# A change to a kernel

A Trainium2 kernel in Tile for eight cores. Each change is traced through the code before it is run; then its result is given, and at the end why.

## The inputs

From the reference program:

~~~python
D_MODEL = 1024
BATCH = 1
SEQ = 1024
DEPTH = 1
HEAD_DIM = 64
A_Q_HEADS = 8
A_KV_HEADS = 2
B_HEADS = 8
D_MIX = (A_Q_HEADS + B_HEADS) * HEAD_DIM
A_Q_W = A_Q_HEADS * HEAD_DIM
A_KV_W = A_KV_HEADS * HEAD_DIM
B_W = B_HEADS * HEAD_DIM
D_IN = A_Q_W + 2 * A_KV_W + 3 * B_W
WINDOW = 128
BLOCK = 128
ROT_DIMS = HEAD_DIM // 4
ROPE_THETA = 500000.0
GRID_W = 64
NA_ROWS_MAX = 8
NA_COLS = 16
N_EXPERTS = 32
TOP_K = 4
D_FF = 1024
SWIGLU_LIMIT = 7.0
SWIGLU_ALPHA = 1.702
MOE_BLOCK = 128
EPS = 1e-5
NEG = -1e30
kernel_name = "hybrid_swa_natten_moe_adaln"
_first_inputs = setup_float32
_narrow_inputs = setup_float32
_drawn_inputs = setup_float32
def setup_float32(seed: int = 0) -> dict:
    key = jax.random.key(0)
    ks = jax.random.split(key, 20)
    f32 = jnp.float32
    nrm = lambda k, shape, sc: jax.random.normal(k, shape, f32) * sc
    return {
        "x": nrm(ks[0], (BATCH, SEQ, D_MODEL), 1.0),
        "c": nrm(ks[1], (BATCH, D_MODEL), 1.0),
        "w_ada": nrm(ks[2], (DEPTH, D_MODEL, 6 * D_MODEL), D_MODEL ** -0.5),
        "b_ada": nrm(ks[3], (DEPTH, 6 * D_MODEL), 0.02),
        "w_in": nrm(ks[4], (DEPTH, D_MODEL, D_IN), D_MODEL ** -0.5),
        "sink": nrm(ks[5], (DEPTH, A_Q_HEADS), 1.0),
        "rpb": nrm(ks[6], (DEPTH, B_HEADS, 2 * NA_ROWS_MAX - 1, 2 * NA_COLS - 1), 0.5),
        "g_out_a": 1.0 + nrm(ks[7], (DEPTH, A_Q_W), 0.02),
        "g_out_b": 1.0 + nrm(ks[8], (DEPTH, B_W), 0.02),
        "w_out": nrm(ks[9], (DEPTH, D_MIX, D_MODEL), D_MIX ** -0.5),
        "w_router": nrm(ks[10], (DEPTH, D_MODEL, N_EXPERTS), D_MODEL ** -0.5),
        "b_router": nrm(ks[11], (DEPTH, N_EXPERTS), 0.01),
        "w_gate_up": nrm(ks[12], (DEPTH, N_EXPERTS, D_MODEL, 2 * D_FF), D_MODEL ** -0.5),
        "b_gate_up": nrm(ks[13], (DEPTH, N_EXPERTS, 2 * D_FF), 0.01),
        "w_down": nrm(ks[14], (DEPTH, N_EXPERTS, D_FF, D_MODEL), D_FF ** -0.5),
        "b_down": nrm(ks[15], (DEPTH, N_EXPERTS, D_MODEL), 0.01),
        "g_final": 1.0 + nrm(ks[16], (D_MODEL,), 0.02),
    }
def setup_float32(seed=0):
    import zlib
    import numpy as np
    out = dict(_first_inputs(seed))
    spreads = {}
    factors = {}
    for name, (base, spread) in spreads.items():
        noise = np.random.default_rng([zlib.crc32(name.encode()), seed]).standard_normal(out[name].shape)
        drawn = base * np.exp(spread * noise) if base else spread * noise
        out[name] = __import__('jax').numpy.asarray(drawn.astype(out[name].dtype))
    for name, factor in factors.items():
        out[name] = (out[name] * factor).astype(out[name].dtype)
    return out
def setup_float32(seed=0):
    out = dict(_narrow_inputs(seed))
    wider = {'sink': 6.69,
     'g_out_a': 3.14,
     'g_out_b': 3.15,
     'b_gate_up': 12.0,
     'b_down': 12.0,
     'g_final': 3.26}
    for name, times in wider.items():
        mean = out[name].mean()
        out[name] = (mean + times * (out[name] - mean)).astype(out[name].dtype)
    return out
def setup_float32(seed=0):
    import zlib
    import numpy as np
    out = dict(_drawn_inputs(seed))
    spreads = {}
    factors = {}
    for name, (base, spread) in spreads.items():
        noise = np.random.default_rng([zlib.crc32(name.encode()), seed]).standard_normal(out[name].shape)
        drawn = base * np.exp(spread * noise) if base else spread * noise
        out[name] = __import__('jax').numpy.asarray(drawn.astype(out[name].dtype))
    for name, factor in factors.items():
        out[name] = (out[name] * factor).astype(out[name].dtype)
    return out
def setup_inputs():
    return {k: jnp.asarray(v).astype(jnp.bfloat16) for k, v in setup_float32(0).items()}
~~~

## The kernel

This version passes the check below. Parts that the changes do not touch are left out, as marked.

~~~python
import numpy as np
import ml_dtypes
import concourse.bass as bass
import concourse.tile as tile
from concourse import mybir
from concourse.kernels.custom_comms.mesh import tile_mesh_allgather_device, tile_mesh_alltoall_device
BF = mybir.dt.bfloat16
F32 = mybir.dt.float32
ALU = mybir.AluOpType
ACTF = mybir.ActivationFunctionType
AX = mybir.AxisListType
RG = [list(range(8))]
NEG = -1e30
P = 128
# ... lines 15 to 20 left out
FP16 = mybir.dt.float16
I32 = mybir.dt.int32
U32 = mybir.dt.uint32
ET = mybir.EngineType
def consts_np():
# ... lines 26 to 28 left out
    cs, sn = np.cos(ang).astype(np.float32), np.sin(ang).astype(np.float32)
# ... lines 30 to 32 left out
    maskA = np.zeros((128, 384), np.float32)
    maskA[:, 0:128] = np.where(k >= q, 0, NEG)
    maskA[:, 256:384] = np.where(k <= q, 0, NEG)
    qq = np.arange(64)
    cst = np.clip(qq - 8, 0, 48)
    D = np.zeros((32, 64, 64), np.float32)
    for kk in range(64):
        for qv in range(64):
            if cst[qv] <= kk < cst[qv] + 16:
                D[kk - qv + 15, kk, qv] = 1.0
# ... lines 43 to 54 stand in the diff
    iota64 = np.tile(np.arange(64, dtype=np.float32), (128, 1))
    rpack = np.concatenate([tokid, trash, iota16, iota64], axis=1)
    R = np.zeros((32, 2, 8, 128), np.float32)
# ... lines 58 to 60 left out
    return (np.ascontiguousarray(f32pack), np.ascontiguousarray(bfpack),
            np.ascontiguousarray(D.reshape(32, 4096).astype(ml_dtypes.bfloat16)),
            np.ascontiguousarray(rpack), np.ascontiguousarray(rpack.astype(np.float16)), np.ascontiguousarray(R.reshape(32, 2048).astype(np.float16)))
# ... lines 64 to 69 left out
def colrow(nc, s, out, col, n):
    for h in range(0, n, 4):
# ... lines 72 to 74 left out
        nc.scalar.copy(out=out[:, h * P:(h + 4) * P], in_=gp[:].rearrange("p a b -> p (a b)"))
def phase_attention(tc, ins, s):
    nc = tc.nc
    cp, wp, ps, big = s.cp, s.wa, s.ps, s.big
    pid = s.pid
    ld, ld2 = nc.sync, nc.scalar
    f32p, bfp, Dt, rpk, rpk16, Rk = consts_np()
    wada = big.tile([P, 8, 6, P], BF, name="wada")
    hT = big.tile([P, 8, 1024], BF, name="hT")
    wqkv = big.tile([P, 8, 384], BF, name="wqkv")
# ... lines 85 to 93 stand in the diff
    Dm = big.tile([P, 4096], BF, name="Dm")
    c8 = cp.tile([8, P], BF, name="c8")
    ld2.dma_start(out=c8[:], in_=ins["c"][0, :].rearrange("(a p) -> a p", p=P))
    cf_t = nc.inline_tensor(f32p, name="cf_tab")
# ... lines 98 to 105 stand in the diff
    nc.scalar.activation(out=ct[:], in_=c8[:], func=ACTF.Exp, scale=-1.0)
    chain = []
    def paced(d, lag):
        if len(chain) >= lag:
            tc.add_manual_dep(d.ins, chain[-lag].ins.name, mybir.DependencyInfo(mybir.DependencyClass.Sync, mybir.DependencyReason.DATA), reason="pace")
        chain.append(d)
    wa_v = ins["w_ada"][0].rearrange("(k p) (s c) -> p k s c", p=P, s=6)
    def load_ada(sec):
        paced(ld.dma_start(out=wada[:, :, sec, :], in_=wa_v[:, :, sec, bass.ds(pid * P, P)]), 3)
# ... lines 115 to 118 left out
    for j in range(8):
        if j % 2 == 0:
            xt = big.tile([P, 2, 1024], BF, name=f"xt{j // 2}", tag=f"xt{j // 2}")
        paced(ld.dma_start(out=xt[:, j % 2, :], in_=ins["x"][0, j * P:(j + 1) * P, :]), 3)
        xts.append(xt[:, j % 2, :])
    win = ins["w_in"]
    kvh = pid // 4
    offs = [pid * 64, pid * 64 + 768, kvh * 64 + 512, pid * 64 + 1280, kvh * 64 + 640, pid * 64 + 1792]
    for g, o_ in enumerate(offs):
# ... lines 128 to 139 stand in the diff
    ld.dma_start(out=gouts[0:4, :], in_=ins["g_out_a"][0, :].rearrange("(a p) -> a p", p=P))
    ld.dma_start(out=gouts[4:8, :], in_=ins["g_out_b"][0, :].rearrange("(a p) -> a p", p=P))
    for sec in range(2, 6):
# ... lines 143 to 164 stand in the diff
    nc.vector.reciprocal(ct2[:], ct1[:])
    ca = wp.tile([8, P], F32, name="ca")
    nc.vector.tensor_mul(ca[:], ct2[:], c8[:])
    cps = ps.tile([P, 8], F32, name="cps", tag="mm")
    nc.tensor.transpose(cps[:], ca[:], identf[0:8, 0:8])
# ... lines 170 to 172 left out
    mod = cp.tile([P, 48], F32, name="mod")
# ... lines 174 to 187 left out
    def mod_use(h):
        s0, s1 = secs[h]
        sl = slice(8 * s0, 8 * s1)
# ... lines 191 to 197 left out
    for j in range(8):
        xt = xts[j]
        tp = ps.tile([P, 8, P], BF, name="tp", tag="tp")
# ... lines 201 to 212 left out
    s.mod, s.sc1 = mod, sc1
# ... lines 214 to 228 left out
    nc.scalar.copy(out=rowb[:], in_=rbp[:])
    gmb = big.tile([P, 1024], F32, name="gmb", tag="xt0")
    scb = big.tile([P, 1024], F32, name="scb", tag="xt1")
    shb = big.tile([P, 1024], F32, name="shb", tag="xt2")
    gT = cp.tile([P, 8], F32, name="gT")
    wr = Dm[:, 3072:3584].bitcast(F32).rearrange("p (k c) -> p k c", k=8)
    wrf = Dm[:, 3584:4096].bitcast(F32).rearrange("p (k c) -> p k c", k=8)
    br = cp.tile([P, 32], F32, name="br")
    def mod_rows():
        mod_use(1)
        nc.vector.tensor_scalar(out=mod[:, 32:40], in0=mod[:, 32:40], scalar1=1.0, scalar2=None, op0=ALU.add)
        mtp = ps.tile([32, P], F32, name="mtp", tag="tp")
        nc.tensor.transpose(mtp[:], mod[:, 16:48], identf)
        mts = big.tile([32, P], F32, name="mts")
# ... lines 243 to 256 stand in the diff
        for half in range(2):
            tb = ps.tile([P, 32, 16], F32, name="tb", tag="mm")
            for kk in range(32):
                for h in range(2):
                    nc.tensor.matmul(tb[64 * h:64 * h + 64, kk, 0:15], lhsT=Dv[:, half * 32 + kk, :], rhs=rpbT[:, :], start=True, stop=True)
            dst0 = T2b[0:64, :].rearrange("p (o k) -> p k o", k=64)
            nc.vector.tensor_scalar(out=dst0[:, half * 32:half * 32 + 32, :], in0=tb[0:64, :, 0:15], scalar1=8.0, scalar2=None, op0=ALU.mult)
# ... lines 264 to 271 stand in the diff
            nc.tensor.matmul(pj[:], lhsT=hT[:, k, j * P:(j + 1) * P], rhs=wq2[:, k, :], start=(k == 0), stop=(k == 7))
        nc.vector.scalar_tensor_tensor(out=qkv[:, j, :], in0=pj[:], scalar=rs[:, j:j + 1], in1=rowb[:], op0=ALU.mult, op1=ALU.add)
        xr = qkv[:, j, 0:256].rearrange("p (g c) -> p g c", g=2)
        t1 = wp.tile([P, 2, 16], F32, name="t1", tag="t1")
        t2 = wp.tile([P, 2, 16], F32, name="t2", tag="t2")
        nc.vector.tensor_mul(t1[:], xr[:, :, 0:16], rope[:, j:j + 1, 0:16].to_broadcast([P, 2, 16]))
        nc.vector.tensor_mul(t2[:, :, 0:8], xr[:, :, 8:16], rope[:, j:j + 1, 16:24].to_broadcast([P, 2, 8]))
        nc.vector.tensor_mul(t2[:, :, 8:16], xr[:, :, 0:8], rope[:, j:j + 1, 24:32].to_broadcast([P, 2, 8]))
        nc.vector.tensor_add(xr[:, :, 0:16], t1[:], t2[:])
    def qk_t(j):
        tq = ps.tile([P, 2, P], BF, name="tq", tag="tp")
# ... lines 283 to 302 stand in the diff
            Sb = SbA[actr[0] % 3]
# ... lines 304 to 357 stand in the diff
             ((A, 6), 7), ((A, 7), 7), ((B, 5), 7), ((B, 6), 7), ((B, 7), 7)]
    q_s, q_x, q_o = [u for u in units], [], []
    tail_x = [True]
    left = [8, 8]
    done_t = -1
    def unit_step():
        nonlocal q_s, q_x, q_o
        if q_s and q_s[0][1] <= done_t:
# ... lines 366 to 381 left out
    for step in range(40):
        if step < 8:
            proj(step)
            if step == 1:
                bias_tables()
            if step == 3:
                mod_part(1)
# ... lines 389 to 412 stand in the diff
    ta = big.tile([P, 1024], F32, name="ta")
    x2 = cp.tile([P, 1024], F32, name="x2")
    s2 = cp.tile([P, 2], F32, name="s2")
    xT = Dm[:, 0:2048].bitcast(F32).rearrange("p (k c) -> p k c", k=8)
    z = big.tile([P, 1024], F32, name="z", tag="xt3")
    for br_ in range(2):
        tp = ps.tile([P, 4, P], BF, name="tp", tag="tp")
        for g in range(4):
            nc.tensor.transpose(tp[:, g, :], orx[br_][:, 2 * g:2 * g + 2, :].rearrange("p r c -> p (r c)"), ident)
# ... lines 422 to 425 left out
    for br_ in range(2):
        for n in range(2):
            sl = slice(n * 512, (n + 1) * 512)
# ... lines 429 to 441 left out
    for n in range(2):
# ... lines 443 to 445 left out
        if n == 0:
            nc.scalar.copy(out=xT[:, 0:4, :], in_=xp[:])
        else:
            nc.vector.tensor_copy(out=xT[:, 4:8, :], in_=xp[:])
    s.x2 = x2
    nc.vector.tensor_mul(z[:, 512:1024], x2[:, 512:1024], scb[:, 512:1024])
    s2s = cp.tile([P, 1], F32, name="s2s")
    nc.gpsimd.tensor_add(s2s[:], s2[:, 0:1], s2[:, 1:2])
    r2 = cp.tile([P, 1], F32, name="r2")
    rsq(nc, wp, s, r2[:], s2s[:], 1.0 / 1024, 1e-5, 1)
# ... lines 456 to 462 stand in the diff
        nc.vector.scalar_tensor_tensor(out=h2[:, sl], in0=z[:, sl], scalar=r2[:], in1=shb[:, sl], op0=ALU.mult, op1=ALU.add)
    h2_half(0)
    L = cp.tile([P, 32], F32, name="L")
    nc.vector.scalar_tensor_tensor(out=L[:], in0=lg[:], scalar=r2[:], in1=br[:], op0=ALU.mult, op1=ALU.add)
# ... lines 467 to 469 left out
    nc.vector.tensor_scalar(out=nv[:], in0=v8[:, 0:1], scalar1=-1.0, scalar2=None, op0=ALU.mult)
# ... lines 471 to 475 left out
    nc.vector.scalar_tensor_tensor(out=gm[:], in0=L[:], scalar=v8[:, 3:4], in1=eL[:], op0=ALU.is_ge, op1=ALU.mult, accum_out=gs[:])
    gr = cp.tile([P, 1], F32, name="gr")
    nc.vector.reciprocal(gr[:], gs[:])
    G = cp.tile([P, 32], F32, name="G")
    nc.vector.tensor_scalar(out=G[:], in0=gm[:], scalar1=gr[:], scalar2=None, op0=ALU.mult)
    tile_mesh_allgather_device(tc, s.Ga[:], G[:], "R p e -> S p R e", replica_groups=RG)
# ... lines 482 to 500 stand in the diff
    Gl = rp.tile([P, 8, 8], F32, name="Gl")
    nc.vector.tensor_copy(out=Gl[:], in_=s.Ga[:, :, bass.ds((s.pid_dve // 2) * 8, 8)])
    Mb = rp.tile([P, 8, 8], BF, name="Mb")
    nc.vector.tensor_scalar(out=Mb[:], in0=Gl[:], scalar1=0.0, scalar2=None, op0=ALU.is_gt)
    pp = ps.tile([P, 8, 8], F32, name="posp", tag="mm")
    nc.tensor.matmul(pp[:], lhsT=s.U, rhs=Mb[:], start=True, stop=False)
    for j in range(7):
        nc.tensor.matmul(pp[:, j + 1:8, :], lhsT=s.ones[:], rhs=Mb[:, j:j + 1, :].to_broadcast([P, 7 - j, 8]), start=False, stop=(j == 6))
    cps = ps.tile([P, 8], F32, name="cntp", tag="mm")
# ... lines 510 to 529 left out
    def counts():
        cnt = rp.tile([P, 8], F32, name="cnt")
        nc.vector.tensor_copy(out=cnt[:], in_=cps[:])
        cnti = cp.tile([1, 32], I32, name="cnti")
        nc.vector.tensor_copy(out=cnti[:, 0:8], in_=cnt[0:1, :])
        nc.vector.tensor_scalar(out=cnti[:, 8:16], in0=cnt[0:1, :], scalar1=1.0, scalar2=512.0, op0=ALU.max, op1=ALU.min)
        c5 = rp.tile([1, 8], F32, name="c5")
        nc.vector.tensor_scalar(out=c5[:], in0=cnt[0:1, :], scalar1=-512.0, scalar2=1.0, op0=ALU.add, op1=ALU.max)
        nc.vector.tensor_scalar(out=cnti[:, 18:26], in0=c5[:], scalar1=512.0, scalar2=None, op0=ALU.min)
        nc.vector.tensor_reduce(out=cnti[:, 16:17], in_=cnt[0:1, 0:3], axis=AX.X, op=ALU.max)
        nc.vector.tensor_reduce(out=cnti[:, 17:18], in_=cnt[0:1, 3:8], axis=AX.X, op=ALU.max)
        ivd = rp.tile([P, 8, 8], F32, name="ivd")
        nc.vector.tensor_tensor(out=ivd[:], in0=s.rpk[:, 0:8].unsqueeze(1).to_broadcast([P, 8, 8]), in1=cnt[:].unsqueeze(2).to_broadcast([P, 8, 8]), op=ALU.is_ge)
        s.cnti, s.ivd = cnti, ivd
    s.counts = counts
def route_part(tc, s, e0, e1, hi=0, mid=None):
    nc = tc.nc
    ps, rp = s.ps, s.rp
    ne = e1 - e0
# ... lines 549 to 573 left out
def phase_moe(tc, ins, s):
    nc = tc.nc
    cp, ps, mp = s.cp, s.ps, s.mp
    bgT = s.bgT
    xgb = s.xgb
    xgT, hid = s.xgT, s.hid
# ... lines 580 to 582 left out
    cs, ns, mxs = [], [], []
    def vals():
        why = "counts of 0/1 masks over 1024 tokens, clamped where they size an access"
        for out, lo, hi, mn, mx in ((cs, 0, 8, 0, 1024), (ns, 8, 16, 1, 512), (mxs, 16, 18, 0, 1024)):
            _, v = nc.values_load_multi_w_load_instructions(s.cnti[0:1, lo:hi], engs, min_val=mn, max_val=mx, skip_runtime_bounds_check_because=why)
# ... lines 588 to 590 left out
    def nest(c, lo, hi, base, fn):
        if lo >= hi:
            return
        with tc.If(c > base + P * lo):
# ... lines 595 to 601 stand in the diff
            col = seg * 4 + ch
            nc.gpsimd.indirect_dma_start(out=b[:], out_offset=None, in_=s.h2all[:, :], in_offset=bass.IndirectOffsetOnAxis(ap=s.idx[:, e, col:col + 1], axis=0), bounds_check=1151, oob_is_err=True)
        return one
    def gather_all(e):
        if e < 8:
            g = gather(e, 0)
            g(0)
            nest(cs[e], 1, 4, 0, g)
    def transp(e, seg):
        def one(ch):
            b = buf(e, seg, ch)
            tp = ps.tile([P, 8, P], BF, name="tp", tag="tp")
            for k in range(8):
                nc.tensor.transpose(tp[:, k, :], b[:, k * P:(k + 1) * P], s.ident)
            nc.vector.tensor_copy(out=xgT[e % 2][:, :, ch * P:(ch + 1) * P], in_=tp[:])
        return one
# ... lines 618 to 624 left out
        for i, eng in enumerate((nc.tensor, nc.scalar, nc.vector)):
# ... lines 626 to 643 left out
    def down(e, seg):
        wgu, wd = s.w(e)
        def one(ch):
            H = hid[e % 2]
            col = seg * 4 + ch
            y = s.wm.tile([P, 1024], BF, name="y", tag="y")
            for n in range(2):
                py = ps.tile([P, 512], F32, name="py", tag="o")
                for m in range(4):
                    nc.tensor.matmul(py[:], lhsT=H[:, m, ch * P:(ch + 1) * P], rhs=wd[:, m, n * 512:(n + 1) * 512], start=(m == 0), stop=(m == 3))
                nc.scalar.mul(out=y[:, n * 512:(n + 1) * 512], in_=py[:], mul=s.gsl[:, e, col:col + 1])
            sc = nc.gpsimd.indirect_dma_start(out=s.part[:, :], out_offset=bass.IndirectOffsetOnAxis(ap=s.idx[:, e, col:col + 1], axis=0), in_=y[:], in_offset=None, compute_op=ALU.add)
            if seg == 0:
                for o_ in scat.setdefault(e, []):
                    tc.declare_no_dep(sc.ins, o_.ins, reason="disjoint rows")
                scat[e].append(sc)
        return one
    route_part(tc, s, 0, 2, mid=vals)
# ... lines 662 to 685 stand in the diff
        ffn(0, ns[0])
        for e in range(8):
            if e + 1 < 8:
# ... lines 689 to 694 stand in the diff
            if e == 2:
                second(0, 3, mxs[0])
        second(3, 8, mxs[1])
    return run
# ... lines 699 to 720 stand in the diff
    st = s.big.tile([P, 1], F32, name="st")
    nc.gpsimd.tensor_add(st[:], s3[:, 0:1], s3[:, 1:2])
    r32 = s.big.tile([P, 1], F32, name="r32")
    rsq(nc, s.big, s, r32[:], st[:], 1.0 / 1024, 1e-5, 1)
# ... lines 725 to 731 stand in the diff
            eng = nc.sync if h == 0 else nc.scalar
            eng.dma_start(out=outs[0][0, h * 512:(h + 1) * 512, n * 512:(n + 1) * 512].rearrange("(r p) n -> p r n", p=P), in_=fall[:, n, 4 * h:4 * h + 4, :])
def kernel(tc, ins, outs):
    nc = tc.nc
    s = K()
    s.pid = nc.sync.partition_id()
    s.pid_dve = nc.vector.partition_id()
    s.h2all = nc.dram_tensor("h2all", [1152, 1024], BF)
    s.part = nc.dram_tensor("part", [1152, 1024], BF)
    half = s.pid % 2
    with tc.manual_schedule(engines={ET.PE, ET.Activation, ET.DVE, ET.Pool}), tc.sbuf_pool(name="cp", bufs=1) as cp, tc.psum_pool(name="ps", bufs=2) as ps, tc.sbuf_pool(name="we", bufs=1) as we:
# ... lines 743 to 751 stand in the diff
            wgu = pool.tile([P, 8, 1024], BF, name=f"wgu{e}", tag=f"wgu{slot}")
            wd = pool.tile([P, 4, 1024], BF, name=f"wd{e}", tag=f"wd{slot}")
            pieces = []
            for gm in range(2):
                for kh in range(4):
                    pieces.append((wgu[:, 2 * kh:2 * kh + 2, gm * 512:(gm + 1) * 512], ins["w_gate_up"][0, e, 256 * kh:256 * kh + 256, bass.ds(half * 512 + gm * 1024, 512)].rearrange("(k p) n -> p k n", p=P)))
            for kh in range(4):
                pieces.append((wd[:, kh:kh + 1, :], ins["w_down"][0, e, bass.ds(half * 512 + kh * 128, 128), :].rearrange("(k p) n -> p k n", p=P)))
            for o_, i_ in pieces:
                d = nc.sync.dma_start(out=o_, in_=i_)
                if len(prev) >= 3:
                    tc.add_manual_dep(d.ins, prev[-3].ins.name, mybir.DependencyInfo(mybir.DependencyClass.Sync, mybir.DependencyReason.DATA), reason="pace")
                prev.append(d)
            wt[e] = (wgu, wd)
        s.w = lambda e: wt[e]
        s.Ga = cp.tile([P, 8, 32], F32, name="Ga")
        ones = cp.tile([P, P], BF, name="ones")
        nc.gpsimd.memset(ones[:], 1.0)
        s.ones = ones
        s.mhalf = cp.tile([P, 8], F32, name="mhalf")
        nc.gpsimd.memset(s.mhalf[:], -0.5)
# ... lines 773 to 780 stand in the diff
        def late_loads():
            for gm in range(2):
                for e in range(8):
# ... lines 784 to 790 stand in the diff
                nc.sync.dma_start(out=s.part[384 * j:384 * j + 384, :].rearrange("(p a) (b n) -> p (a b) n", p=P, b=2), in_=zz[:].unsqueeze(1).to_broadcast([P, 6, 512]))
            nc.sync.dma_start(out=s.h2all[1024:1152, :].rearrange("p (b n) -> p b n", b=2), in_=zz[:].unsqueeze(1).to_broadcast([P, 2, 512]))
            load_w(0, we, 0)
            load_w(1, we, 1)
        s.late_loads = late_loads
        def bias_gu():
            for gm in range(2):
                bp = s.ps.tile([P, 32], BF, name="bp", tag="tp")
                nc.tensor.transpose(bp[:], brs[gm][:], s.ident[0:32, 0:32])
                nc.vector.tensor_copy(out=s.bgT[:, gm, :], in_=bp[:])
        s.bias_gu = bias_gu
        with tc.sbuf_pool(name="biga", bufs=1) as big, tc.sbuf_pool(name="wa", bufs=2) as wa:
            s.wa = wa
            s.big = big
            phase_attention(tc, ins, s)
        with tc.sbuf_pool(name="wl", bufs=1, reuse_waits="tile") as wl, tc.sbuf_pool(name="mp", bufs=1, reuse_waits="tile") as mp:
            s.mp = mp
            for e in range(2, 5):
                load_w(e, wl, e)
            s.xgb = [mp.tile([P, 1024], BF, name=f"xgb{i}") for i in range(8)]
            s.tmp = [[mp.tile([P, 512], BF, name=f"{nm}{i}") for i in range(2)] for nm in ("g", "u", "t")]
            for t in s.tmp[1] + s.tmp[2]:
                nc.scalar.copy(out=t[:], in_=s.h2[:, 0:512])
            xgT = [mp.tile([P, 8, 512], BF, name=f"xgT{i}") for i in range(2)]
            hid = [mp.tile([P, 4, 512], BF, name=f"hid{i}") for i in range(2)]
            s.xgT, s.hid = xgT, hid
            with tc.sbuf_pool(name="rp", bufs=1, reuse_waits="tile") as rp:
                s.rp = rp
                s.Rk = rp.tile([32, 2048], FP16, name="Rk")
                nc.sync.dma_start(out=s.Rk[:], in_=nc.inline_tensor(Rk, name="rk_tab")[:])
                route_common(tc, s)
# ... lines 822 to 832 stand in the diff
~~~

## The check

Each version is built for the chip and then run in the instruction-level simulator with its race detector on. The run must end, and the outputs must be finite and agree with the reference within bounds. A version can fail by a data race, a semaphore race, a deadlock, NaN or inf, wrong values, a read of memory that it has not written, or a refusal by the build. The simulator fills memory that was never written with NaN and refuses most reads of bytes that still belong to an earlier tile. Tile gives a tile its slot at its first write; tiles of one tag take their slots in the order in which the code first writes them, while other ready work may be reordered; a deadlock over slots is found when the kernel is built.

## Change 1, to the kernel above

~~~diff
--- before.py
+++ after.py
@@ -43,12 +43,10 @@
             else:
                 D[31, kk, qv] = 1.0
     ident = np.eye(128, dtype=np.float32)
-    sh1 = (q == k + 64).astype(np.float32)
-    sh2 = (q == k - 64).astype(np.float32)
     U = (q < k).astype(np.float32)
     tokid = (np.arange(8)[None, :] * 128 + np.arange(128)[:, None]).astype(np.float32)
     f32pack = np.concatenate([ident, rope], axis=1)
-    bfpack = np.concatenate([ident, maskA, sh1, sh2, U], axis=1).astype(ml_dtypes.bfloat16)
+    bfpack = np.concatenate([ident, U, maskA], axis=1).astype(ml_dtypes.bfloat16)
     slot = tokid.copy()
     trash = 1024 + np.arange(128, dtype=np.float32)[:, None]
     iota16 = np.tile(np.arange(16, dtype=np.float32), (128, 1))
@@ -85,9 +83,8 @@
     wq2 = big.tile([P, 8, 384], BF, name="wq2")
     qkv = big.tile([P, 8, 384], BF, name="qkv")
     qkT = big.tile([P, 2, 1024], BF, name="qkT")
-    vsh = big.tile([P, 7, 64], BF, name="vsh")
     T2b = big.tile([P, 960], BF, name="T2b")
-    T2s = big.tile([P, 512], BF, name="T2s")
+    T2s = big.tile([P, 576], BF, name="T2s")
     SbA = [big.tile([P, 385], F32, name=f"SbA{i}") for i in range(3)]
     rowb = big.tile([P, 384], F32, name="rowb")
     o = [big.tile([P, 8, 64], BF, name=f"o{i}") for i in range(2)]
@@ -98,8 +95,9 @@
     cf = cp.tile([P, 128], F32, name="cf")
     ld2.dma_start(out=cf[:], in_=cf_t[:, 0:128])
     cb_t = nc.inline_tensor(bfp, name="cb_tab")
-    cb = cp.tile([P, 896], BF, name="cb")
-    ld2.dma_start(out=cb[:, 0:128], in_=cb_t[:, 0:128])
+    cb = cp.tile([P, 256], BF, name="cb")
+    maskA = big.tile([P, 384], BF, name="maskA")
+    ld2.dma_start(out=cb[:], in_=cb_t[:, 0:256])
     bada = cp.tile([48, P], BF, name="bada")
     ld2.dma_start(out=bada[:], in_=ins["b_ada"][0, :].rearrange("(a p) -> a p", p=P))
     ct = wp.tile([8, P], F32, name="ct")
@@ -128,12 +126,12 @@
         paced(ld.dma_start(out=wqkv[:, :, g * 64:(g + 1) * 64], in_=win[0, :, bass.ds(o_, 64)].rearrange("(k p) n -> p k n", p=P)), 3)
     rcf = big.tile([P, 256], F32, name="rcf")
     ld2.dma_start(out=rcf[:], in_=cf_t[:, 128:384])
-    ld2.dma_start(out=cb[:, 128:896], in_=cb_t[:, 128:896])
+    ld2.dma_start(out=maskA[:], in_=cb_t[:, 256:640])
     rpbT = cp.tile([32, 15], BF, name="rpbT")
     nc.vector.memset(rpbT[:], NEG)
     with nc.allow_non_contiguous_dma(reason="tiny"):
         ld.dma_start(out=rpbT[0:31, :], in_=ins["rpb"][0, bass.ds(pid, 1), :, :].rearrange("a o m -> m (a o)"))
-    ld.dma_start(out=Dm[0:32, :], in_=nc.inline_tensor(Dt, name="d_tab")[:])
+    paced(ld.dma_start(out=Dm[0:32, :], in_=nc.inline_tensor(Dt, name="d_tab")[:]), 3)
     sinkb = cp.tile([P, 1], BF, name="sinkb")
     ld.dma_start(out=sinkb[:], in_=ins["sink"][0:1, bass.ds(pid, 1)].to_broadcast([P, 1]))
     gouts = cp.tile([8, P], BF, name="gouts")
@@ -143,22 +141,18 @@
         load_ada(sec)
     wo = big.tile([P, 8, 1024], BF, name="wo")
     for k in range(4):
-        ld.dma_start(out=wo[:, 2 * k:2 * k + 2, :], in_=ins["w_out"][0, 256 * k:256 * k + 256, :].rearrange("(r p) n -> p r n", p=P))
-    xown = cp.tile([P, 1024], BF, name="xown")
-    ld.dma_start(out=xown[:], in_=ins["x"][0, bass.ds(pid * P, P), :])
+        paced(ld.dma_start(out=wo[:, 2 * k:2 * k + 2, :], in_=ins["w_out"][0, 256 * k:256 * k + 256, :].rearrange("(r p) n -> p r n", p=P)), 3)
+    xown = big.tile([P, 1024], BF, name="xown")
+    paced(ld.dma_start(out=xown[:], in_=ins["x"][0, bass.ds(pid * P, P), :]), 3)
     wr_bf = big.tile([P, 8, 32], BF, name="wr_bf")
-    ld.dma_start(out=wr_bf[:], in_=ins["w_router"][0].rearrange("(k p) n -> p k n", p=P))
-    br_bf = cp.tile([P, 32], BF, name="br_bf")
+    paced(ld.dma_start(out=wr_bf[:], in_=ins["w_router"][0].rearrange("(k p) n -> p k n", p=P)), 3)
+    br_bf = big.tile([P, 32], BF, name="br_bf")
     ld.dma_start(out=br_bf[:], in_=ins["b_router"][0:1, :].to_broadcast([P, 32]))
-    s.bd = cp.tile([32, 1024], BF, name="bd")
-    ld.dma_start(out=s.bd[:], in_=ins["b_down"][0])
     s.late_loads()
     identf = cf[:]
     rope = rcf[:].rearrange("p (j c) -> p j c", j=8)
     ident = cb[:, 0:128]
-    maskA = cb[:, 128:512]
-    sh1, sh2 = cb[:, 512:640], cb[:, 640:768]
-    s.ident, s.identf, s.U = ident, identf, cb[:, 768:896]
+    s.ident, s.identf, s.U = ident, identf, cb[:, 128:256]
     ct1 = wp.tile([8, P], F32, name="ct1")
     nc.vector.tensor_scalar(out=ct1[:], in0=ct[:], scalar1=1.0, scalar2=None, op0=ALU.add)
     ct2 = wp.tile([8, P], F32, name="ct2")
@@ -243,14 +237,18 @@
         nc.vector.tensor_copy(out=mts[:], in_=mtp[:])
         scr = s.scr
         ld.dma_start(out=scr[:, :], in_=mts[:])
-        for i, dst in enumerate((gmb, shb, scb, s.gfb)):
+        for i, dst in enumerate((gmb, shb, scb)):
             ld.dma_start(out=dst[:], in_=scr[8 * i:8 * i + 8, :].rearrange("(o a) p -> o (a p)", o=1).to_broadcast([P, 1024]))
     def router_prep():
         nc.vector.tensor_mul(wr, wr_bf[:], mod[:, 32:40].unsqueeze(2).to_broadcast([P, 8, 32]))
         nc.vector.tensor_copy(out=wrf, in_=wr_bf[:])
+        bcp = ps.tile([32, 1], F32, name="bcp", tag="mm")
+        for k in range(8):
+            nc.tensor.matmul(bcp[:], lhsT=wrf[:, k, :], rhs=mod[:, 24 + k:25 + k], start=(k == 0), stop=(k == 7))
+        bcs = big.tile([32, 1], F32, name="bcs")
+        nc.vector.tensor_copy(out=bcs[:], in_=bcp[:])
         brp = ps.tile([P, 32], F32, name="brp", tag="mm")
-        for k in range(8):
-            nc.tensor.matmul(brp[:], lhsT=mod[:, 24 + k:25 + k].to_broadcast([P, P]), rhs=wrf[:, k, :], start=(k == 0), stop=(k == 7))
+        nc.tensor.matmul(brp[:], lhsT=bcs[:].to_broadcast([32, P]), rhs=identf[0:32, 0:32], start=True, stop=True)
         nc.vector.tensor_add(br[:], brp[:], br_bf[:])
     def bias_tables():
         Dv = Dm[0:32, :].rearrange("m (k q) -> m k q", q=64)
@@ -264,8 +262,10 @@
             dst1 = T2b[64:128, 64:960].rearrange("p (o k) -> p k o", k=64)
             nc.scalar.mul(out=dst1[:, half * 32:half * 32 + 32, :], in_=tb[64:128, :, 0:14], mul=8.0)
         nc.gpsimd.memset(T2b[64:128, 0:64], 0.0)
-        nc.gpsimd.tensor_copy(out=T2s[0:64, :], in_=T2b[0:64, 192:704])
-        nc.gpsimd.tensor_copy(out=T2s[64:128, :], in_=T2b[64:128, 256:768])
+        nc.gpsimd.memset(T2s[0:64, 512:576], NEG)
+        nc.gpsimd.memset(T2s[64:128, 0:64], NEG)
+        nc.gpsimd.tensor_copy(out=T2s[0:64, 0:512], in_=T2b[0:64, 192:704])
+        nc.gpsimd.tensor_copy(out=T2s[64:128, 64:576], in_=T2b[64:128, 256:768])
     def proj(j):
         pj = ps.tile([P, 384], F32, name="pj", tag="mm")
         for k in range(8):
@@ -283,20 +283,25 @@
         for g in range(2):
             nc.tensor.transpose(tq[:, g, :], qkv[:, j, g * P:(g + 1) * P], ident)
         nc.scalar.copy(out=qkT[:, :, j * P:(j + 1) * P], in_=tq[:])
-    def shifted(a, b):
-        pv = ps.tile([P, 7, 64], F32, name="pv", tag="mm")
-        nc.tensor.matmul(pv[:, a:b, :], lhsT=sh1, rhs=qkv[:, a:b, 320:384], start=True, stop=False)
-        nc.tensor.matmul(pv[:, a:b, :], lhsT=sh2, rhs=qkv[:, a + 1:b + 1, 320:384], start=False, stop=True)
-        nc.vector.tensor_copy(out=vsh[:, a:b, :], in_=pv[:, a:b, :])
     st_u = {}
     actr = [0]
+    def window(u):
+        br_, j = u
+        if br_ == 0:
+            lo, hi = max(0, j - 1), min(7, j + 1)
+            return lo, (hi - lo + 1) * P
+        if 2 <= j <= 5:
+            return j - 2, 576
+        return (0 if j < 2 else 4), 512
     def scores(u):
         br_, j = u
-        S = ps.tile([P, 512], F32, name="S", tag="mm")
+        blk, nk = window(u)
+        hp = slice(64 * br_, 64 * br_ + 64)
+        S = ps.tile([P, 1024], F32, name="S", tag="S")
+        for c0 in range(0, nk, 512):
+            c1 = min(c0 + 512, nk)
+            nc.tensor.matmul(S[:, c0:c1], lhsT=qkT[hp, 0, j * P:(j + 1) * P], rhs=qkT[hp, 1, blk * P + c0:blk * P + c1], start=True, stop=True)
         if br_ == 0:
-            lo, hi = max(0, j - 1), min(7, j + 1)
-            nk = (hi - lo + 1) * P
-            nc.tensor.matmul(S[:, 0:nk], lhsT=qkT[0:64, 0, j * P:(j + 1) * P], rhs=qkT[0:64, 1, lo * P:(hi + 1) * P], start=True, stop=True)
             mo = P if j == 0 else 0
             bias = maskA[:, mo:mo + nk]
             init = nsink[:]
@@ -304,54 +309,48 @@
             actr[0] += 1
             off, ne = 384 - nk, nk + 1
         else:
-            nk = 512
-            for h in range(2):
-                r = 2 * j + h
-                st = min(max(r - 4, 0), 8)
-                nc.tensor.matmul(S[64 * h:64 * h + 64, :], lhsT=qkT[64:128, 0, r * 64:(r + 1) * 64], rhs=qkT[64:128, 1, st * 64:st * 64 + 512], start=True, stop=True)
-            if 2 <= j <= 5:
+            if nk == 576:
                 bias = T2s[:]
             else:
-                r = 2 * j
-                st = min(max(r - 4, 0), 8)
-                bo = (st - r + 7) * 64
+                bo = (2 * blk - 2 * j + 7) * 64
                 bias = T2b[:, bo:bo + 512]
             init = -NEG
-            Sb = wp.tile([P, 512], F32, name="Sb", tag="Sb", bufs=3)
-            off, ne = 0, 512
+            Sb = wp.tile([P, 576], F32, name="Sb", tag="Sb")
+            off, ne = 0, nk
         nm = wp.tile([P, 1], F32, name="nm", tag="nm", bufs=3)
         nc.vector.tensor_tensor_reduce(out=Sb[:, off:off + nk], in0=S[:, 0:nk], in1=bias, scale=-0.125, scalar=init, op0=ALU.add, op1=ALU.min, accum_out=nm[:])
-        Pb = wp.tile([P, 513], BF, name="Pb", tag="Pb", bufs=4)
+        Pb = wp.tile([P, 577], BF, name="Pb", tag="Pb", bufs=4)
         den = wp.tile([P, 1], F32, name="den", tag="den", bufs=4)
         nc.scalar.activation(out=Pb[:, 0:ne], in_=Sb[:, off:off + ne], func=ACTF.Exp, bias=nm[:], scale=-1.0, accum_out=den[:])
         st_u[u] = [nk, Pb, den, None]
+    ctr = [0]
     def ptrans(u):
-        br_, j = u
         nk, Pb, den, _ = st_u[u]
-        pt = ps.tile([P, 4, P], BF, name="pt", tag="tp")
-        for b in range(nk // P):
+        pt = ps.tile([P, 5, P], BF, name="pt", tag="tp")
+        PT = wp.tile([P, 5, P], BF, name="PT", tag="PT", bufs=3)
+        eng = nc.scalar.copy if ctr[0] % 3 == 2 else nc.vector.tensor_copy
+        ctr[0] += 1
+        nf = nk // P
+        for b in range(nf):
             nc.tensor.transpose(pt[:, b, :], Pb[:, b * P:(b + 1) * P], ident)
-        PT = wp.tile([P, 4, P], BF, name="PT", tag="PT", bufs=3)
-        nc.vector.tensor_copy(out=PT[:, 0:nk // P, :], in_=pt[:, 0:nk // P, :])
+        if nk % P:
+            nc.tensor.transpose(pt[0:64, nf, :], Pb[:, nf * P:nf * P + 64], ident)
+        eng(out=PT[:, 0:nf, :], in_=pt[:, 0:nf, :])
+        if nk % P:
+            eng(out=PT[0:64, nf, :], in_=pt[0:64, nf, :])
         st_u[u][3] = PT
     def outp(u):
         br_, j = u
+        blk, nk = window(u)
         nk, Pb, den, PT = st_u[u]
         rd = wp.tile([P, 1], F32, name="rd", tag="rd", bufs=3)
         nc.vector.reciprocal(rd[:], den[:])
         O = ps.tile([P, 64], F32, name="O", tag="o")
-        if br_ == 0:
-            nb = nk // P
-            lo = max(0, j - 1)
-            for b in range(nb):
-                nc.tensor.matmul(O[:], lhsT=PT[:, b, :], rhs=qkv[:, lo + b, 256:320], start=(b == 0), stop=(b == nb - 1))
-        else:
-            for b in range(4):
-                for h in range(2):
-                    r = 2 * j + h
-                    st = min(max(r - 4, 0), 8)
-                    rhs = qkv[:, st // 2 + b, 320:384] if st % 2 == 0 else vsh[:, (st - 1) // 2 + b, :]
-                    nc.tensor.matmul(O[64 * h:64 * h + 64, :], lhsT=PT[:, b, 64 * h:64 * h + 64], rhs=rhs, start=(b == 0), stop=(b == 3))
+        c = 256 + 64 * br_
+        nb = (nk + P - 1) // P
+        for b in range(nb):
+            kp = min(P, nk - b * P)
+            nc.tensor.matmul(O[:], lhsT=PT[0:kp, b, :], rhs=qkv[0:kp, blk + b, c:c + 64], start=(b == 0), stop=(b == nb - 1))
         nc.scalar.mul(out=o[br_][:, j, :], in_=O[:], mul=rd[:])
     A, B = 0, 1
     units = [((A, 0), 1), ((A, 1), 2), ((A, 2), 3), ((B, 0), 3), ((B, 1), 3), ((A, 3), 4), ((B, 2), 4), ((A, 4), 5), ((A, 5), 6), ((B, 3), 6), ((B, 4), 6),
@@ -389,24 +388,21 @@
                 gps = ps.tile([P, 8], BF, name="gps", tag="tp")
                 nc.tensor.transpose(gps[:], gouts[:], ident[0:8, 0:8])
                 nc.vector.tensor_copy(out=gT[:], in_=gps[:])
-            if step == 6:
-                mod_rows()
-        if 2 <= step < 10:
-            qk_t(step - 2)
-            done_t = step - 2
-            if done_t == 4:
-                shifted(0, 4)
-            if done_t == 6:
-                shifted(4, 6)
-            if done_t == 7:
-                shifted(6, 7)
         unit_step()
-        if 6 <= step < 10:
+        if 5 <= step < 10:
             unit_step()
-        if step == 10:
+        if 1 <= step < 9:
+            qk_t(step - 1)
+            done_t = step - 1
+        if step == 9:
+            mod_rows()
+        if step == 11:
             router_prep()
         if not (q_s or q_x or q_o):
             break
+    wps = ps.tile([P, 512], F32, name="wps", tag="o")
+    for r in range(8):
+        nc.tensor.matmul(wps[:], lhsT=ident, rhs=wo[:, 0, 0:512], start=(r == 0), stop=(r == 7))
     so = cp.tile([P, 2], F32, name="so")
     ro2 = cp.tile([P, 2], F32, name="ro2")
     mT = Dm[:, 2048:3072].rearrange("p (k c) -> p k c", k=8)
@@ -456,7 +452,7 @@
     lg = ps.tile([P, 32], F32, name="lg", tag="mm")
     for k in range(8):
         nc.tensor.matmul(lg[:], lhsT=xT[:, k, :], rhs=wr[:, k, :], start=(k == 0), stop=(k == 7))
-    h2 = cp.tile([P, 1024], BF, name="h2")
+    h2 = big.tile([P, 1024], BF, name="h2")
     s.h2 = h2
     def h2_half(n):
         sl = slice(n * 512, (n + 1) * 512)
@@ -482,19 +478,12 @@
     tile_mesh_allgather_device(tc, s.h2all[0:1024, :], h2[:], "R p n -> S (R p) n", replica_groups=RG)
     silu0 = cp.tile([P, 1], F32, name="silu0")
     nc.scalar.activation(out=silu0[:], in_=nv[:], func=ACTF.Silu)
+    s.bias_gu()
     GT = cp.tile([32, P], BF, name="GT")
-    def bdown():
-        Gt = ps.tile([32, P], F32, name="Gt", tag="mm")
-        nc.tensor.transpose(Gt[:], G[:], identf)
-        nc.vector.tensor_copy(out=GT[:], in_=Gt[:])
-        for n in range(2):
-            sl = slice(n * 512, (n + 1) * 512)
-            yb = ps.tile([P, 512], F32, name="yb", tag="o")
-            nc.tensor.matmul(yb[:], lhsT=GT[:], rhs=s.bd[:, sl], start=True, stop=True)
-            zb = s.hid[1][:].rearrange("p a b -> p (a b)").bitcast(F32)[:, sl]
-            nc.vector.tensor_mul(zb, yb[:], s.gfb[:, sl])
-            nc.gpsimd.tensor_add(x2[:, sl], x2[:, sl], zb)
-    s.bdown = bdown
+    Gt = ps.tile([32, P], F32, name="Gt", tag="mm")
+    nc.tensor.transpose(Gt[:], G[:], identf)
+    nc.vector.tensor_copy(out=GT[:], in_=Gt[:])
+    s.GT = GT
 def route_common(tc, s):
     nc = tc.nc
     cp, ps, rp = s.cp, s.ps, s.rp
@@ -595,7 +584,7 @@
             fn(lo)
             nest(c, lo + 1, hi, base, fn)
     def buf(e, seg, ch):
-        return xgb[8 + ch] if seg else xgb[4 * (e % 2) + ch]
+        return xgb[8 + (e % 3)] if seg else xgb[4 * (e % 2) + ch]
     def gather(e, seg):
         def one(ch):
             b = buf(e, seg, ch)
@@ -662,24 +651,28 @@
     gather_all(0)
     gather_all(1)
     route_part(tc, s, 2, 8)
-    s.bdown()
-    s.bias_gu()
-    with tc.If(mxs[0] > 512):
-        route_part(tc, s, 0, 3, hi=1)
-    with tc.If(mxs[1] > 512):
-        route_part(tc, s, 3, 8, hi=1)
+    def second_prep(e0, e1, c):
+        with tc.If(c > 512):
+            route_part(tc, s, e0, e1, hi=1)
+            for e in range(e0, min(e1, e0 + 3)):
+                with tc.If(cs[e] > 512):
+                    gather(e, 1)(0)
     def second(e0, e1, c):
         with tc.If(c > 512):
             for e in range(e0, e1):
                 with tc.If(cs[e] > 512):
                     n2 = nc.values_load(s.cnti[0:1, 18 + e:19 + e], nd, min_val=1, max_val=512)
-                    for ch in range(4):
-                        gather(e, 1)(ch)
-                    for ch in range(4):
-                        transp(e, 1)(ch)
+                    g, t, d = gather(e, 1), transp(e, 1), down(e, 1)
+                    if e >= e0 + 3:
+                        g(0)
+                    t(0)
+                    def more(ch):
+                        g(ch)
+                        t(ch)
+                    nest(cs[e], 1, 4, 512, more)
                     ffn(e, n2)
-                    for ch in range(4):
-                        down(e, 1)(ch)
+                    d(0)
+                    nest(cs[e], 1, 4, 512, d)
     def run():
         transp_all(0)
         gather_all(2)
@@ -689,6 +682,10 @@
                 transp_all(e + 1)
                 ffn(e + 1, ns[e + 1])
             gather_all(e + 3)
+            if e == 0:
+                second_prep(0, 3, mxs[0])
+            if e == 5:
+                second_prep(3, 8, mxs[1])
             d = down(e, 0)
             d(0)
             nest(cs[e], 1, 4, 0, d)
@@ -699,22 +696,28 @@
 def phase_final(tc, ins, outs, s):
     nc = tc.nc
     cp, ps = s.cp, s.ps
+    gfb = s.big.tile([P, 1024], F32, name="gfb")
+    gfin = s.big.tile([P, 1024], BF, name="gfin")
+    bd = s.big.tile([32, 1024], BF, name="bd")
+    nc.sync.dma_start(out=bd[:], in_=ins["b_down"][0])
+    nc.sync.dma_start(out=gfb[:], in_=s.scr[24:32, :].rearrange("(o a) p -> o (a p)", o=1).to_broadcast([P, 1024]))
+    nc.sync.dma_start(out=gfin[:], in_=ins["g_final"][:].unsqueeze(0).to_broadcast([P, 1024]))
     prx = s.big.tile([P, 2, 8, 512], BF, name="prx")
     fall = s.big.tile([P, 2, 8, 512], BF, name="fall")
     x3 = s.big.tile([P, 1024], F32, name="x3")
     s3 = s.big.tile([P, 2], F32, name="s3")
+    wps = ps.tile([P, 512], F32, name="wps", tag="o")
+    for r in range(24):
+        nc.tensor.matmul(wps[:], lhsT=s.ident, rhs=s.hid[0][:, 0, :], start=(r == 0), stop=(r == 23))
     for n in range(2):
         tile_mesh_alltoall_device(tc, prx[:, n], s.part[0:1024, n * 512:(n + 1) * 512], "R (S p) n -> S p R n", replica_groups=RG)
     for n in range(2):
-        if n == 0:
-            wps = ps.tile([P, 512], F32, name="wps", tag="o")
-            for r in range(16):
-                nc.tensor.matmul(wps[:], lhsT=s.ident, rhs=s.gfin[:, 0:512], start=(r == 0), stop=(r == 15))
         yp = ps.tile([P, 512], F32, name="yp", tag="mm")
+        nc.tensor.matmul(yp[:], lhsT=s.GT[:], rhs=bd[:, n * 512:(n + 1) * 512], start=True, stop=False)
         for r in range(8):
-            nc.tensor.matmul(yp[:], lhsT=s.ident, rhs=prx[:, n, r, :], start=(r == 0), stop=(r == 7))
+            nc.tensor.matmul(yp[:], lhsT=s.ident, rhs=prx[:, n, r, :], start=False, stop=(r == 7))
         sl = slice(n * 512, (n + 1) * 512)
-        nc.vector.tensor_mul(x3[:, sl], yp[:], s.gfb[:, sl])
+        nc.vector.tensor_mul(x3[:, sl], yp[:], gfb[:, sl])
         nc.vector.tensor_add(x3[:, sl], x3[:, sl], s.x2[:, sl])
         junk = s.big.tile([P, 512], BF, name=f"junk3{n}")
         nc.scalar.activation(out=junk[:], in_=x3[:, sl], func=ACTF.Square, accum_out=s3[:, n:n + 1])
@@ -725,7 +728,7 @@
     fin = s.big.tile([P, 1024], BF, name="fin")
     for n in range(2):
         sl = slice(n * 512, (n + 1) * 512)
-        nc.vector.scalar_tensor_tensor(out=fin[:, sl], in0=x3[:, sl], scalar=r32[:], in1=s.gfin[:, sl], op0=ALU.mult, op1=ALU.mult)
+        nc.vector.scalar_tensor_tensor(out=fin[:, sl], in0=x3[:, sl], scalar=r32[:], in1=gfin[:, sl], op0=ALU.mult, op1=ALU.mult)
         tile_mesh_allgather_device(tc, fall[:, n], fin[:, sl], "R p n -> S p R n", replica_groups=RG)
     for n in range(2):
         for h in range(2):
@@ -743,9 +746,10 @@
         s.cp = cp
         class PS:
             def tile(self, shape, dt, name=None, tag=None):
-                n = {"mm": 4, "tp": 2, "o": 2}[tag]
+                n = s.psb[tag]
                 return ps.tile(shape, dt, name=name, tag=tag, bufs=n)
         s.ps = PS()
+        s.psb = {"mm": 2, "tp": 2, "o": 2, "S": 1}
         wt = {}
         prev = []
         def load_w(e, pool, slot):
@@ -773,8 +777,6 @@
         s.bgT = cp.tile([P, 2, 32], F32, name="bgT")
         s.rpk = cp.tile([P, 9], F32, name="rpk")
         s.rpk16 = cp.tile([P, 89], FP16, name="rpk16")
-        s.gfb = cp.tile([P, 1024], F32, name="gfb")
-        s.gfin = cp.tile([P, 1024], BF, name="gfin")
         s.scr = nc.dram_tensor("scr", [32, P], F32)
         brs = [cp.tile([32, P], BF, name=f"bgr{gm}") for gm in range(2)]
         _, _, _, rpk, rpk16, Rk = consts_np()
@@ -784,7 +786,6 @@
                     nc.sync.dma_start(out=brs[gm][4 * e:4 * e + 4, :], in_=ins["b_gate_up"][0, e, bass.ds(half * 512 + gm * 1024, 512)].rearrange("(m p) -> m p", p=P))
             nc.sync.dma_start(out=s.rpk[:], in_=nc.inline_tensor(np.ascontiguousarray(rpk[:, 0:9]), name="rpk_tab")[:])
             nc.sync.dma_start(out=s.rpk16[:], in_=nc.inline_tensor(rpk16, name="rpk16_tab")[:])
-            nc.sync.dma_start(out=s.gfin[:], in_=ins["g_final"][:].unsqueeze(0).to_broadcast([P, 1024]))
             zz = s.big.tile([P, 512], BF, name="zz")
             nc.gpsimd.memset(zz[:], 0.0)
             for j in range(3):
@@ -822,11 +823,10 @@
                 s.counts()
                 for e in range(5, 8):
                     load_w(e, we if e < 7 else wl, e - 5)
-                moe = phase_moe(tc, ins, s)
-            with tc.sbuf_pool(name="wm", bufs=4, reuse_waits="tile") as wm:
-                s.wm = wm
-                s.xgb += [wm.tile([P, 1024], BF, name=f"xgx{i}", bufs=1) for i in range(4)]
-                moe()
+                with tc.sbuf_pool(name="wm", bufs=3, reuse_waits="tile") as wm:
+                    s.wm = wm
+                    s.xgb += [wm.tile([P, 1024], BF, name=f"xgx{i}", bufs=1) for i in range(3)]
+                    phase_moe(tc, ins, s)()
         with tc.sbuf_pool(name="bigc", bufs=1) as big:
             s.big = big
             phase_final(tc, ins, outs, s)
~~~

### Trace

1. Hunks, in order.
- `bfpack` becomes ident, U, maskA (640 columns). `vsh` goes and `T2s` grows to 576.
- `cb` shrinks to 256 columns and `maskA` moves to `big`.
- More loads are paced. `xown`, `br_bf` and `h2` move from `cp` to `big`, and `bd` moves to the final phase.
- `gfb` leaves `mod_rows`. `router_prep` computes the router bias through `bcp`/`bcs`.
- `scores`, `ptrans` and `outp` use one window per unit, with PSUM tag `S`.
- The step schedule shifts, and a warm-up `wps` is added.
- `bdown` is replaced by `GT` used in `phase_final`. `bias_gu` runs earlier.
- The overflow path becomes `second_prep`/`second` with three buffers.
- `gfb`, `gfin` and `bd` are loaded in `bigc`. A warm-up reads `s.hid[0]`.
- PSUM counts become mm 2, tp 2, o 2, S 1. `wm` nests inside `rp`.

2. Constants. `np.concatenate([ident, U, maskA], axis=1)` gives 0:128, 128:256 and 256:640. The loads take `cb_t[:, 0:256]` and `cb_t[:, 256:640]`, and `s.U` is `cb[:, 128:256]`. All agree. No printed line still names `sh1`, `sh2` or `vsh`.

3. Does the window cover the right keys? Previously row r = 2j+h started at clip(r-4, 0, 8).
- j=0: both rows start at 0. `window` gives block 0, 512 keys, and bo = 7*64 = 448, ending at 960, the width of `T2b`.
- j=2: starts are 0 and 1. Block 0 with 576 keys covers rows 0 to 8.
- j=5: starts are 6 and 7. Block 3 covers rows 6 to 14.
- j=7: start 8. Block 4, bo = (8-14+7)*64 = 64, ending at 576.

For 576 keys, the lower half's last 64 columns and the upper half's first 64 are set to NEG, and the other 512 come from the old `T2b` slices. All four quarters of `T2s` are written. A score masked by those NEG columns yields Sb near 1.25e29, and exp of its negative is 0.

4. PSUM for `S`: 1024 fp32 is 4 KiB, two banks. The matmuls write 0:512 and 512:576, one bank each, as the Trainium skill's one-bank rule for a matmul requires. Total: 2+2+2+2 = 8 banks, exactly full. With one slot, the next unit's matmul waits for `tensor_tensor_reduce`, which stands in the same `scores` call, so nothing later in program order is needed. That wait also separates branch A's row tile (partitions 0-63) from branch B's (64-127) in this bank.

5. `ptrans`: `pt` is 5*128*2 = 1280 B, within a bank. For nk=576, four full transposes and one from `Pb[:, 512:576]` to 64 partitions are written. The copies read 0:4 on 128 partitions and index 4 on 64. `outp` takes kp = 64 at b=4, so neither PT's nor pt's unwritten half is read. Value block blk+4 = j+2 is at most 7. The K=64 matmul starts at partition 0 and shares rows with the K=128 ones, and they issue in order in one group.

6. Steps. `qk_t(step - 1)` runs after `unit_step()`, so step k sees done_t = k-2. Assuming one score per call, steps 3 and 4 take one each and steps 5 to 9 two each, making 12. Four remain for steps 10 to 13, so the break cannot skip `router_prep` at step 11. Unit (B,4) needs blocks 2 to 6 and carries 6; (B,2) needs block 4 and carries 4. The body of `unit_step` is left out.

7. Could the smaller "mm" count lock up? `bcp` is copied before `brp` is used. `tb` is consumed each half. `posp` and `cntp` can be live together, which fits two. Lines 510 to 529, the ffn and `mod_part` are left out; nothing printed holds three.

8. Router bias: `bcp[e] = sum wrf[i,k,e] * mod[i,24+k]`, then broadcast `bcs` times identity gives the same row on every partition. This is the old sum reordered. `mod_rows` at step 9 precedes it and adds 1 to `mod[:, 32:40]` as before. `Dm`'s table was last read in step 1.

9. Final bias. Formerly x2 += (GT·bd)*gfb; now GT·bd opens group `yp` with start=True, the eight identity matmuls add, and the sum is multiplied by gfb and added to x2. Equal algebra. `scr[24:32]` was written by `ld.dma_start(out=scr[:, :], ...)` in `mod_rows`, rows 24 to 31 being mod 40:48. `gfin` and `bd` each have a load before their reads.

10. Overflow path. Buffers `8 + (e % 3)` for experts 0-2 and 3-5 are distinct. Experts 6 and 7 reuse those of 3 and 4 after their transposes. `second_prep(3, 8, ...)` at e==5 follows `second(0, 3, ...)` at e==2. `nest(cs[e], 1, 4, 512, more)` tests 640, 768 and 896. `rp` is still open around these calls.

11. Who reads tiles of closed pools? `h2` is now in `biga`, yet `nc.scalar.copy(out=t[:], in_=s.h2[:, 0:512])` stands after that pool closes. Likewise `rhs=s.hid[0][:, 0, :]` in `phase_final` reads a tile of closed `mp`.

For h2, if addresses follow the printed creation order, the biga tiles before it come to roughly 110 KiB. `wl` takes 72 KiB, `xgb` and `tmp` reach 94, `xgT` 110, then `hid`. The copies' targets therefore lie below h2, and the likely overlapping tile, `hid`, is first written much later. For hid, the printed `bigc` tiles stay near 50 KiB, well below it.

12. Does a release count later readers? The printed code has a case: `load_w(5, we, 0)` is traced before `ffn(0, ns[0])` reads the previous holder of that slot, in a version that passes. So a slot there waits for readers traced afterwards. That supports the h2 and hid reads being ordered, though a closed pool is not the same case as a shared tag. A builder check on closed pools remains possible, and no printed line shows one.

13. Is all of `hid[0][:, 0, :]` written? `down` reads whole 128-column chunks of H, but the ffn's writes are left out. The warm-up product is never read, but an unwritten-read refusal could still matter. Removing `bdown` also removes a full write of `hid[1]`; whether the ffn writes all columns cannot be seen.

14. Space: `cp` loses about 13 KiB and `wm` 4 KiB, while `rp` now coexists with `wm`. The hidden `rp` tiles prevent a total.

15. Weighing. The window arithmetic, bank count, masks and bias algebra close. The riskiest access is the read of `s.h2` after `biga`, with `s.hid[0]` second. A refusal there, as a stale read, is the leading possible fault, followed by lack of space. Neither is established by printed lines, and the slot reuse of `load_w(5, we, 0)` is the line that best supports the accesses. The forecast leans towards a pass, with moderate confidence.

Verdict before the run: it passes the check (chance of passing: 57 in 100).

### Result

The version deadlocked.

~~~text
concourse.bass_interp.DeadlockException: Deadlock detected!
Core 0, ins I-1308, BassTilePoolBoundary (release boundary of pool biga) from kernel.py::803 deadlocked waiting for instruction I-1372, InstTensorCopy from kernel.py::814 to complete in instruction I-1308
Core 0, ins I-1308, BassTilePoolBoundary (release boundary of pool biga) from kernel.py::803 deadlocked waiting for instruction I-1374, InstTensorCopy from kernel.py::814 to complete in instruction I-1308
Core 0, ins I-1308, BassTilePoolBoundary (release boundary of pool biga) from kernel.py::803 deadlocked waiting for instruction I-5866, BassTileRelease from test.py::544 to start in instruction I-1308
Core 0, ins I-1309, BassTilePoolBoundary (alloc boundary of pool wl) from kernel.py::807 deadlocked waiting for instruction I-1308, BassTilePoolBoundary (release boundary of pool biga) from kernel.py::803 to start in instruction I-1309
Core 0, ins I-1312, BassTilePoolBoundary (alloc boundary of pool mp) from kernel.py::807 deadlocked waiting for instruction I-1308, BassTilePoolBoundary (release boundary of pool biga) from kernel.py::803 to start in instruction I-1312
Core 0, ins I-1317, InstDMACopy from kernel.py::765 deadlocked waiting for instruction I-1309, BassTilePoolBoundary (alloc boundary of pool wl) from kernel.py::807 to complete in instruction I-1317
Co
~~~

## Trying a fix

The message shows a cycle. I-1308, the release boundary of `biga`, waits for copies I-1372 and I-1374 at line 814. I-1309 and I-1312, the alloc boundaries of `wl` and `mp`, wait for I-1308. The copies match `nc.scalar.copy(out=t[:], in_=s.h2[:, 0:512])`: they write `mp` tiles, so they need that pool open, yet read `h2`, which the change moved from `cp` to `big`. I-5866 is likely a tile release; the message is cut after it. Step 11 named this read, but step 12 judged it ordered. If the copies and the pools stay as they are, a repair needs a finite, written source outside `biga`. `x2` in `cp` supplies it without the 2 KiB that moving `h2` back would cost. The same slip is the `phase_final` warm-up reading `s.hid[0]` after `mp` closes; `gfin` replaces it.

~~~diff
--- before.py
+++ after.py
@@ -709,5 +709,5 @@
     wps = ps.tile([P, 512], F32, name="wps", tag="o")
     for r in range(24):
-        nc.tensor.matmul(wps[:], lhsT=s.ident, rhs=s.hid[0][:, 0, :], start=(r == 0), stop=(r == 23))
+        nc.tensor.matmul(wps[:], lhsT=s.ident, rhs=gfin[:, 0:512], start=(r == 0), stop=(r == 23))
     for n in range(2):
         tile_mesh_alltoall_device(tc, prx[:, n], s.part[0:1024, n * 512:(n + 1) * 512], "R (S p) n -> S p R n", replica_groups=RG)
@@ -812,5 +812,5 @@
             s.tmp = [[mp.tile([P, 512], BF, name=f"{nm}{i}") for i in range(2)] for nm in ("g", "u", "t")]
             for t in s.tmp[1] + s.tmp[2]:
-                nc.scalar.copy(out=t[:], in_=s.h2[:, 0:512])
+                nc.scalar.copy(out=t[:], in_=s.x2[:, 0:512])
             xgT = [mp.tile([P, 8, 512], BF, name=f"xgT{i}") for i in range(2)]
             hid = [mp.tile([P, 4, 512], BF, name=f"hid{i}") for i in range(2)]
~~~

No printed access to a `biga` tile then follows that pool's close, so its release boundary no longer depends on `mp`. `x2` has both halves written and no later writer is printed; `gfin` is loaded before the warm-up, in the pool then open. No tile grows, so the space total stays. The main risk is a second fault behind the first, in the overflow path or in left-out lines, because the deadlock stopped the run before the experts. Chance of passing: 77 in 100.

The patched version passed the check.

The run confirms that the two lines cure the fault; the patched version was not run on a chip. The `s.hid[0]` hunk was not tested alone, and its matmul writes PSUM, so "The same slip" is unproven. "x2 has both halves written" rests on left-out lines. "the deadlock stopped the run" is wrong: the build stopped. "I-5866 is likely a tile release; the message is cut after it" is wrong too: the message names it a `BassTileRelease`, and goes on with the waits of I-1309, I-1312 and I-1317 before it is cut. Given up: the warm-up may no longer start before `gfin` is loaded.

## Why change 1 failed

The rule, which the message bears out: a pool's release boundary waits even for readers of its tiles that are traced after the pool closes, and the pools opened next on its bytes wait for that boundary. A reader that writes into such a pool therefore waits for itself. The edge from the copies to the allocation of `mp` comes from the code, since their targets are `mp` tiles.

Before the change, `h2` was a tile of `cp`, which is still open at that loop, so the same line closed no cycle.

On a chip. The build stops while the instructions are being ordered, so no program exists and nothing reaches a chip.

The trace in hindsight. Step 11 found the deciding line, but then compared addresses, which do not matter to a boundary that covers the whole pool.

Step 12 took false support from a different case. `load_w(5, we, 0)` waits for later `ffn(0, ns[0])` reads inside one open pool, and those reads need nothing from that load. The step assumed that a counted later reader is thereby safe and did not ask what the copy itself waits for.

Step 15 accordingly feared a stale read or lack of space, not a cycle.

The second suspect, `rhs=s.hid[0][:, 0, :]`, also reads a closed pool. Its matmul writes a PSUM tile, not a `bigc` tile, so the same cycle does not follow from the printed lines. The patched version reads `gfin[:, 0:512]` there instead, so whether the old read alone would pass was not run.

To carry over. When a change moves a tile into a shorter-lived pool, list every reader traced after that pool closes and check what each one waits for, first of all the allocation of the pool that it writes. If any of that waits for the closed pool's release, directly or through other instructions, the build deadlocks.
